# A change to a kernel

A Trainium2 kernel in raw Bass. Each change is traced through the code before it is run; then its result is given, and at the end why.

## The inputs

From the reference program:

~~~python
D_MODEL = 1024
BATCH = 1
SEQ = 512
DEPTH = 2
DEC_BATCH = 8
DEC_SEQ = 16
PAST_LEN = 256
CHUNK = 64
N_HEADS = 8
HEAD_DIM = 64
ATT_W = N_HEADS * HEAD_DIM
IDX_HEADS = 4
IDX_DIM = 64
TOPK_MAX = 256
CONV_W = 512
CONV_K = 3
D_FF = 2816
Q_BLOCK = 64
ROPE_THETA = 10000.0
EPS = 1e-6
NEG = -1e30
IDX_SCALE = (IDX_DIM ** -0.5) * (IDX_HEADS ** -0.5)
IN_SIZES = (ATT_W, ATT_W, ATT_W, IDX_HEADS * IDX_DIM, IDX_DIM, IDX_HEADS, CONV_W, CONV_W, CONV_W, 2 * D_MODEL)
W_IN_COLS = sum(IN_SIZES)
kernel_name = 'dsa_shortconv_macaron_stream_step'
_drawn_inputs = setup_inputs
def setup_inputs(seed: int = 0) -> dict:
    key = jax.random.key(seed)
    ks = jax.random.split(key, 20)
    f = jnp.float32
    def w(k, shape, fan_in):
        return jax.random.normal(k, shape, f) * (fan_in ** -0.5)
    def gain(k, shape):
        return 1.0 + 0.01 * jax.random.normal(k, shape, f)
    return {
        'x_prompt': jax.random.normal(ks[0], (BATCH, SEQ, D_MODEL), f),
        'x_sample': jax.random.normal(ks[1], (DEC_BATCH, DEC_SEQ, D_MODEL), f),
        'cache_k': jax.random.normal(ks[2], (DEPTH, DEC_BATCH, PAST_LEN, N_HEADS, HEAD_DIM), f),
        'cache_v': jax.random.normal(ks[3], (DEPTH, DEC_BATCH, PAST_LEN, N_HEADS, HEAD_DIM), f),
        'cache_kidx': jax.random.normal(ks[4], (DEPTH, DEC_BATCH, PAST_LEN, IDX_DIM), f),
        'state_conv': jax.random.normal(ks[5], (DEPTH, DEC_BATCH, CONV_K - 1, CONV_W), f),
        'ffn1_norm': gain(ks[6], (DEPTH, D_MODEL)),
        'ffn1_up': w(ks[7], (DEPTH, D_MODEL, 2 * D_FF), D_MODEL),
        'ffn1_down': w(ks[8], (DEPTH, D_FF, D_MODEL), D_FF),
        'mix_norm': gain(ks[9], (DEPTH, D_MODEL)),
        'w_in': w(ks[10], (DEPTH, D_MODEL, W_IN_COLS), D_MODEL),
        'conv_w': w(ks[11], (DEPTH, CONV_K, CONV_W), CONV_K),
        'w_branch': w(ks[12], (DEPTH, ATT_W + CONV_W, D_MODEL), ATT_W),
        'w_out': w(ks[13], (DEPTH, D_MODEL, D_MODEL), D_MODEL),
        'ffn2_norm': gain(ks[14], (DEPTH, D_MODEL)),
        'ffn2_up': w(ks[15], (DEPTH, D_MODEL, 2 * D_FF), D_MODEL),
        'ffn2_down': w(ks[16], (DEPTH, D_FF, D_MODEL), D_FF),
        'final_norm': gain(ks[17], (D_MODEL,)),
    }
def setup_inputs(seed=0):
    import zlib
    import numpy as np
    out = dict(_drawn_inputs(seed))
    spreads = {}
    factors = {'ffn1_norm': 4.025,
     'ffn2_norm': 51.784,
     'final_norm': 188.797,
     'mix_norm': 3.648,
     'cache_k': 3.185,
     'cache_v': 4.357}
    for name, (base, spread) in spreads.items():
        noise = np.random.default_rng([zlib.crc32(name.encode()), seed]).standard_normal(out[name].shape)
        drawn = base * np.exp(spread * noise) if base else spread * noise
        out[name] = __import__('jax').numpy.asarray(drawn.astype(out[name].dtype))
    for name, factor in factors.items():
        out[name] = (out[name] * factor).astype(out[name].dtype)
    return out
~~~

## The kernel

This version passes the check below. Parts that the changes do not touch are left out, as marked.

~~~python
from contextlib import ExitStack
import numpy as np
import concourse.bass as bass
from concourse import mybir
D_MODEL, SEQ, DEPTH, STREAMS, NEW, PAST = 1024, 512, 2, 8, 16, 256
HEADS, HD, ATT_W = 8, 64, 512
IDX_HEADS, CONV_W, D_FF = 4, 512, 2816
EPS = 1e-6
TOP_PROMPT = min(256, SEQ // 4)
TOP_STREAM = min(256, (PAST + NEW) // 4)
P = 128
T = SEQ + STREAMS * NEW
KEYS = PAST + NEW
HALF = T // 2
KB = D_MODEL // P
# ... lines 16 to 18 left out
AB = ATT_W // P
CB = CONV_W // P
PLAIN = 3
# ... lines 22 to 58 left out
FFN_TILES = 2 * PLAIN + KB
FFN_RES = 2 * PLAIN + KB
Q_AT, V_AT = 3, 3 + 2 * AB + 1
PROJ = V_AT + KB // 2 + 3 * CB
PROJ_RES = 3 + 2 * AB + 1 + 3 * CB
MIX_TILES = PROJ + 3 * KB + KB
FFN1_AT, MIX_AT, FFN2_AT = 0, FFN_TILES, FFN_TILES + MIX_TILES
# ... lines 66 to 68 left out
TILES = 2 * FFN_TILES + MIX_TILES
# ... lines 70 to 92 left out
assert GATE_AT % 2 == FFN_TILES % 2 == PLAIN * 2 % 2 == TILES % 2 == RESULTS % 2 == MIX_AT % 2 == MIX_RES % 2 == CONV_AT % 2 == CONV_RES % 2 == 0
EARLY_CONV = 6
HALF_TILES = (Q_AT, Q_AT + 1)
# ... lines 96 to 104 left out
SUM_ORDER = ((0, 1, 5), (2, 6, 3, 7, 4))
# ... lines 106 to 114 left out
F = mybir.dt.float32
R = mybir.dt.float32r
# ... lines 117 to 120 left out
def build(nc, wts, x_in, gains_in, cos_in, sin_in, ident_in, bmask_in, convw_in, state_in,
          kcache_in, vcache_in, kidx_in, y_out, k_out, v_out, ki_out, conv_out):
    ctx = ExitStack()
    with ctx:
# ... lines 125 to 132 left out
        def halves(ap):
            return ap.rearrange("p (a n) -> p a n", a=2)
# ... lines 135 to 139 left out
        w_raw, w_raw_at = new("w_raw", [P, 2, KB * P])
        w_hi, w_hi_at = new("w_hi", [P, 2, KB * P], R)
        w_lo, w_lo_at = new("w_lo", [P, 2, KB * P], R)
# ... lines 143 to 167 left out
        sq, sq_at = new("sq", [P, T])
        acc, acc_at = new("acc", [P, T])
# ... lines 170 to 206 left out
        last_a = at("last_a", [P, T], F, g_hi_at + 4 * T * PLAIN)
        last_b = at("last_b", [P, T], F, g_lo_at + 4 * T * PLAIN)
# ... lines 209 to 214 left out
        pair_hi = [halves(g_hi[:, 6 + c, :]) for c in range(2)] + [h_hi[:, 0:2, HALF:T]]
        pair_lo = [halves(g_lo[:, 6 + c, :]) for c in range(2)] + [h_lo[:, 0:2, HALF:T]]
# ... lines 217 to 229 left out
        gains, _ = new("gains", [P, (3 * DEPTH + 1) * KB])
# ... lines 231 to 245 left out
        bank = ctx.enter_context(nc.psum_tensor("bank", [P, 4, 512], F))
        logit_banks = [bank[:, 0, :], bank[:, 1, :]]
        turn_banks = [bank[:, 2, :], lin[1][:, 1, :]]
        value_banks = [lin[1][:, 0, :]] + [bank[:, i, :] for i in range(4)]
        out_banks = [bank[:, 3, :], lin[1][:, 0, :]]
        left = [bank[:, 0, 0:HALF], bank[:, 3, 0:HALF]]
        middle = [bank[:, 1, 0:HALF], lin[0][:, 0, 0:HALF]]
# ... lines 253 to 258 stand in the diff
        spread_out = bank[:, 0:4, 0:PART]
        def res(slot):
            return lin[slot][:, :, 0:HALF]
        class Signal:
            def __init__(self, name, per_layer, ahead=0):
                self.sem = ctx.enter_context(nc.semaphore(name))
                self.per_layer, self.ahead = per_layer, ahead
            def count(self, L, k):
                return L * self.per_layer + (k + self.ahead)
# ... lines 268 to 271 left out
        hi_ready = Signal("hi_ready", TILES)
        lo_ready = Signal("lo_ready", TILES)
        tile_done = Signal("tile_done", TILES)
        evacuated = Signal("evacuated", RESULTS, 2)
        silu_done = Signal("silu_done", 2 * PLAIN)
        silu_scaled = Signal("silu_scaled", 2 * (PLAIN - 1))
# ... lines 278 to 314 left out
        sq_done = Signal("sq_done", 3 * KB)
        acc_done = Signal("acc_done", 3 * KB)
# ... lines 317 to 398 left out
            return is_up(k) and JOBS[k][1] in WAITING
        def g_early(k):
            return g_wait[:, 0:HALF] if waiting(k) else tmp[:, 0, 0:HALF]
        def g_late(k):
            return g_wait[:, HALF:T] if waiting(k) else tmp[:, 0, HALF:T]
        def pairs_landed(L, q):
# ... lines 405 to 410 stand in the diff
        def _(sp):
            for j in range(KB):
                if j in (0, 2):
                    s = j // 2
                    sp.dma_start(w_raw[:, s, :], wts[s]).then_inc(raw_in[s], 16)
                sp.dma_start(x[:, j, :], x_in[:, j, :]).then_inc(x_landed[j], 16)
            for dst, src in ((ident[:, :], ident_in), (bmask_f[:, :], bmask_in)):
                sp.dma_start(dst, src).then_inc(consts_in, 16)
            def load(L, n, weight, after_odd=None, cols=KB * P):
                if after_odd is None:
                    sp.wait_ge(lo_ready.sem, lo_ready.count(L, n - 1))
                else:
                    pair_free(L, after_odd)
                sp.dma_start(w_raw[:, n % 2, 0:cols], wts[L * WEIGHTS + weight][:, 0:cols]).then_inc(raw_in[n % 2], 16)
# ... lines 425 to 439 left out
            def load_ffn(L, f, n0, w0):
                for n in range(2, 2 * PLAIN):
                    load(L, n0 + n, w0 + n)
                q, n1 = f * NJ, n0 + 2 * PLAIN
                for k in range(1, NJ):
                    if k == 1:
                        sp.wait_ge(lo_ready.sem, lo_ready.count(L, n1))
                    load_job(L, q + k, w0)
                for j in range(KB):
                    load(L, n1 + j, w0 + down_weight(SPLIT_GROUPS, j), after_odd=q + NJ - 2 if j < 2 else None, cols=LAST * P)
                    if j == 1 and f and L < DEPTH - 1:
                        pair_free(L, q + NJ - 1)
                        load_job(L + 1, 0, 0)
            for L in range(DEPTH):
                load_ffn(L, 0, FFN1_AT, 0)
                for n in range(MIX_TILES):
                    load(L, MIX_AT + n, FFN_WEIGHTS + n)
# ... lines 457 to 462 left out
                for n in range(2 if L < DEPTH - 1 else 0):
                    load(L, TILES + n, WEIGHTS + n)
        @block.gpsimd
        def _(pool):
            def low(L, k, i=0, half=None, tokens=None, alone=False, all_cols=KB * P):
                cols = slice(0, all_cols) if half is None else slice(half * KB * P // 2, (half + 1) * KB * P // 2)
                pool.wait_ge(hi_ready.sem, hi_ready.count(L, k + 1) + 2 * i)
# ... lines 470 to 472 left out
                ins = nc.gpsimd.tensor_tensor(w_lo[:, s, cols], w_raw[:, s, cols], w_hi[:, s, cols].bitcast(F),
                                              ALU.subtract)
                if half != 0 or alone:
                    ins.then_inc(lo_ready.sem, 1)
# ... lines 477 to 482 left out
            def weigh_past(L, ct):
                st, sc, first = state[:, ct, :, :], past[:, ct, :, :], past[:, CB, :, 0:1]
# ... lines 485 to 491 left out
                nc.gpsimd.tensor_tensor(first, st[:, :, 1:2], w[1], ALU.mult).then_inc(conv_past.sem, 1)
                pool.wait_ge(conv_past.sem, conv_past.count(L, 4 * ct + 2))
                nc.gpsimd.tensor_tensor(sc[:, :, 0:1], sc[:, :, 0:1], first, ALU.add).then_inc(conv_past.sem, 2)
            def convolve(L, ct, part_=None):
# ... lines 496 to 501 left out
                for out, src, after in {None: steps, 0: steps[:2], 1: steps[2:]}[part_]:
# ... lines 503 to 506 left out
                    nc.gpsimd.tensor_tensor(out, out, src, ALU.add).then_inc(conv_step.sem, 1)
# ... lines 508 to 511 left out
            def low_strip(L, q, name):
                block_ = {"A11": 0, "A12": 1, "A22": 3}[name]
                k = job(q)[1]
                cols = slice(0, width(k))
                pool.wait_ge(strip_hi_done[name].sem, strip_hi_done[name].count(L, q + 1))
                nc.gpsimd.tensor_tensor(strip_lo[name][:, cols], raw_pair[k % 2][:, block_, cols],
# ... lines 518 to 524 stand in the diff
                        low_strip(L, q + k + 1, "A11")
                    if k >= DVE_JOBS:
                        low_strip(L, q + k, "A22")
                    if DVE_JOBS <= k + 1 < NJ:
                        low_strip(L, q + k + 1, "A12")
                for k in range(KB):
# ... lines 531 to 537 stand in the diff
                        low(L, MIX_AT + k)
                with pool.Fori(0, (CONV_AT - MIX_AT - Q_AT - 3) // 2) as i:
                    for k in range(2):
                        low(L, MIX_AT + Q_AT + 3 + k, i)
                for k in range(3):
                    low(L, CONV_AT + k)
# ... lines 544 to 585 left out
        def _(pe):
            def passes(out, s, c, rhs_hi, rhs_lo, first, last):
                whi, wlo = w_hi[:, s, c * P:(c + 1) * P], w_lo[:, s, c * P:(c + 1) * P]
                for n, (w, a) in enumerate(((whi, rhs_hi), (whi, rhs_lo), (wlo, rhs_hi))):
                    for half in range(2):
                        ins = nc.tensor.matmul(out[:, half, :], w, a[:, half * HALF:(half + 1) * HALF],
                                               start=first and n == 0, stop=last and n == 2)
                return ins
            def linear(L, n, m, s, hi, lo, blocks=KB, before_last=None, out=None, after_block=None, frees_rows=False):
                out = res(s) if out is None else out
                pe.wait_ge(evacuated.sem, evacuated.count(L, m - 1))
                pe.wait_ge(lo_ready.sem, lo_ready.count(L, n + 1))
# ... lines 598 to 606 left out
            def first_linear(L, n, m, p):
                s = n % 2
                pe.wait_ge(evacuated.sem, evacuated.count(L, m - 1))
                pe.wait_ge(lo_ready.sem, lo_ready.count(L, n + 1))
# ... lines 611 to 616 left out
            def value_tile(L, j):
                n = MIX_AT + V_AT + j
                pe.wait_ge(lo_ready.sem, lo_ready.count(L, n + 1))
                for c in range(2):
                    w = [z[:, n % 2, c * ATT_W:(c + 1) * ATT_W] for z in (w_hi, w_lo)]
# ... lines 622 to 627 left out
            def sum_squares(L, p):
                pe.wait_ge(acc_done.sem, acc_done.count(L, p * KB))
                for g in range(4):
                    ins = nc.tensor.matmul(bank[32 * g:32 * g + 32, 2, 0:PART], ones[:, 0:1].to_broadcast([P, 32]),
                                           acc[:, g * PART:(g + 1) * PART], start=True, stop=True)
                ins.then_inc(sum_done.sem, 1)
            def sum_last_squares():
                for i, part_ in enumerate((acc, sq)):
                    if i == 0:
                        pe.wait_ge(acc_done.sem, acc_done.count(DEPTH - 1, 3 * KB - 1))
                    else:
                        pe.wait_ge(half_squared, 1)
                    for g in range(4):
                        if i == 1 and g == 2:
                            pe.wait_ge(sq_done.sem, sq_done.count(DEPTH - 1, 3 * KB))
                        ins = nc.tensor.matmul(bank[32 * g:32 * g + 32, 2, 0:PART], ones[:, 0:1].to_broadcast([P, 32]),
                                               part_[:, g * PART:(g + 1) * PART], start=i == 0, stop=i == 1)
                ins.then_inc(sum_done.sem, 1)
            def sum_first_squares(j):
# ... lines 647 to 650 left out
                first, last = SUM_ORDER[0][0], SUM_ORDER[-1][-1]
                for g in range(4):
                    ins = nc.tensor.matmul(bank[32 * g:32 * g + 32, 2, 0:PART], ones[:, 0:1].to_broadcast([P, 32]),
                                           squares[:, j, g * PART:(g + 1) * PART], start=j == first, stop=j == last)
                if j == last:
                    ins.then_inc(sum_done.sem, 1)
            def opening_pair():
                def half_products(s, w, a, c, first=False, last=False):
                    for half in range(2):
                        ins = nc.tensor.matmul(lin[s][:, half, 0:HALF], w[:, s, c * P:(c + 1) * P],
                                               a[:, c, half * HALF:(half + 1) * HALF], start=first, stop=last)
                    return ins
                for c in range(KB):
                    pe.wait_ge(h_hi_done.sem, h_hi_done.count(0, c + 1 - KB))
                    if c == 0:
                        pe.wait_ge(hi_ready.sem, hi_ready.count(0, 1))
                    half_products(0, w_hi, h_hi, c, first=c == 0)
                    if 2 <= c < BOTH_TILES:
                        half_products(1, w_hi, h_hi, c)
                    pe.wait_ge(h_ready.sem, h_ready.count(0, c + 1 - KB))
                    half_products(0, w_hi, h_lo, c)
                    if 2 <= c < BOTH_TILES:
                        half_products(1, w_hi, h_lo, c)
                    if c == 1:
                        pe.wait_ge(hi_ready.sem, hi_ready.count(0, 2))
                        for b in range(2):
                            half_products(1, w_hi, h_hi, b, first=b == 0)
                            half_products(1, w_hi, h_lo, b)
                    for j in SUM_ORDER[c - 3] if 3 <= c < 3 + len(SUM_ORDER) else ():
                        sum_first_squares(j)
                for s in range(2):
                    for c in range(BOTH_TILES, KB) if s else ():
                        half_products(s, w_hi, h_hi, c)
                        half_products(s, w_hi, h_lo, c)
                    pe.wait_ge(lo_ready.sem, lo_ready.count(0, s + 1))
                    for c in range(KB):
                        ins = half_products(s, w_lo, h_hi, c, last=c == KB - 1)
# ... lines 688 to 690 left out
            def spread_r(L, p):
                pe.wait_ge(newton.sem, newton.count(L, 5 * p))
                for g in range(4):
                    rows = slice(32 * g, 32 * g + 32)
                    ins = nc.tensor.matmul(bank[:, g, 0:PART], pick[rows, 0:1].to_broadcast([32, P]),
# ... lines 696 to 819 left out
            def ffn(L, f, n0, m0):
# ... lines 821 to 828 left out
                n0, m0 = n0 + 2 * PLAIN, m0 + 2 * PLAIN
                jobs(L, f, q, m0)
                for s, c in [(0, c) for c in range(LAST - 1)] + [(1, 0), (0, LAST - 1)] + [(1, c) for c in range(1, LAST)]:
                    if c == 0:
                        pe.wait_ge(evacuated.sem, evacuated.count(L, m0 + s - 1))
                        pe.wait_ge(lo_ready.sem, lo_ready.count(L, n0 + s + 1))
# ... lines 835 to 839 left out
                n0, m0 = n0 + 2, m0 + 2
                with pe.Fori(0, KB // 2 - 1) as i:
                    for s in range(2):
                        pe.wait_ge(evacuated.sem, evacuated.count(L, m0 + s - 1 + 2 * i))
                        pe.wait_ge(lo_ready.sem, lo_ready.count(L, n0 + s + 1 + 2 * i))
# ... lines 845 to 943 left out
            for _ in range(WARM_UP):
                nc.tensor.matmul(bank[:, 3, :], ones[:, 0:1].to_broadcast([P, P]), ones[:, 0:1].to_broadcast([P, 512]),
                                 start=True, stop=True)
            for L in range(DEPTH):
                ffn(L, 0, FFN1_AT, 0)
                first_linear(L, MIX_AT, MIX_RES, 1)
                n, m = MIX_AT + 1, MIX_RES + 1
# ... lines 951 to 965 left out
                for part_ in range(2):
                    pe.wait_ge(lo_ready.sem, lo_ready.count(L, n + 1))
# ... lines 968 to 976 left out
                for t in range(TT):
                    nc.tensor.matmul(bank[:, 3, t:t + 1], r[0:1, t * P:(t + 1) * P], ones[0:1, 0:1],
                                     start=True, stop=True)
                for t in range(TT):
                    ins = nc.tensor.transpose(bank[:, 2, IDX_HEADS * t:IDX_HEADS * (t + 1)],
# ... lines 982 to 1002 left out
                for step in range(NU + 3):
# ... lines 1004 to 1009 left out
                    def piece(tile, c):
                        n, m = CONV_AT + EARLY_CONV + tile, CONV_RES + EARLY_CONV + tile
                        if c == 0:
                            pe.wait_ge(evacuated.sem, evacuated.count(L, m if tile else m - 1))
                            pe.wait_ge(lo_ready.sem, lo_ready.count(L, n + 1))
# ... lines 1015 to 1026 left out
                with pe.Fori(0, KB // 2) as jj:
                    pe.wait_ge(evacuated.sem, evacuated.count(L, GATE_RES))
                    for j2 in range(2):
                        for s in range(2):
# ... lines 1031 to 1034 left out
                            pe.wait_ge(lo_ready.sem, lo_ready.count(L, GATE_AT + 1 + 3 * j2 + s + 6 * jj))
# ... lines 1036 to 1040 left out
                        pe.wait_ge(lo_ready.sem, lo_ready.count(L, GATE_AT + 3 + 3 * j2 + 6 * jj))
                        pe.wait_ge(mixed.sem, mixed.count(L, 3 * j2 + 6 * jj))
                        for part_ in range(2):
                            for c in range(AB):
                                b = part_ * AB + c
                                ins = passes(bank[:, 2 * part_:2 * part_ + 2, 0:HALF], ring, b,
# ... lines 1047 to 1057 left out
            spread_r(DEPTH, 0)
        @block.scalar
        def _(act):
            def split(L, k, i=0, step=2, cols=KB * P):
                s = k % 2
                act.wait_ge(tile_done.sem, L * TILES + (k - 1) + (step * i))
                act.wait_ge(raw_in[s], L * (8 * TILES) + 16 * (k // 2 + 1) + (8 * step) * i)
                nc.scalar.activation(w_hi[:, s, 0:cols], w_raw[:, s, 0:cols], ACT.Copy).then_inc(hi_ready.sem, 1)
            def norm_block(L, p, j):
# ... lines 1067 to 1080 stand in the diff
            def closing(L, n0, m0, p, next_q=None, cols=KB * P):
                for j in range(KB):
                    more = (L, p) != (DEPTH - 1, 3) or j + 2 < KB
                    if j < KB - 1 and more and not (j == 0 and p == 2):
                        split(L, n0 + j + 2, cols=cols if j + 2 < KB else KB * P)
                    if (L, p, j) == (DEPTH - 1, 3, KB - 1):
# ... lines 1087 to 1096 left out
                if more:
                    split(L, n0 + KB + 1)
# ... lines 1099 to 1158 left out
            def keep_g(L, q):
# ... lines 1160 to 1167 left out
                else:
                    nc.scalar.activation(pair_hi[half_block(p)[2]], halves(tmp[:, 0, :]), ACT.Copy).then_inc(g_hi_done.sem, 1)
# ... lines 1170 to 1187 left out
            def first_job(L, f, q, n, m):
# ... lines 1189 to 1213 left out
                keep_first_half(L, f, PLAIN - 1, last_a[:, 0:HALF], last_a[:, HALF:T])
# ... lines 1215 to 1264 left out
            def ffn(L, f, n0, m0):
# ... lines 1266 to 1279 left out
                n0, m0 = n0 + 2 * PLAIN, m0 + 2 * PLAIN
# ... lines 1281 to 1287 left out
            def relu(L, u):
# ... lines 1289 to 1292 left out
                nc.scalar.activation(prob[:, u % 2, 0:n], bank[:, u % 4, 0:n], ACT.Relu).then_inc(relu_done.sem, 1)
# ... lines 1294 to 1364 left out
            def first_split(s):
                act.wait_ge(raw_in[s], 16)
                nc.scalar.activation(w_hi[:, s, :], w_raw[:, s, :], ACT.Copy).then_inc(hi_ready.sem, 1)
# ... lines 1368 to 1371 left out
            def first_square(j):
                nc.scalar.activation(squares[:, j, :], x[:, j, :], ACT.Square).then_inc(first_squares, 1)
# ... lines 1374 to 1385 left out
            for L in range(DEPTH):
# ... lines 1387 to 1393 left out
                def swap_halves():
# ... lines 1395 to 1401 left out
                    for quarter in range(4):
                        to, from_ = 32 * (quarter ^ 1), 32 * (quarter % 2 if ki else quarter)
                        ins = nc.scalar.activation(halves(tmp[to:to + 32, turns % 2, :]), src[from_:from_ + 32],
                                                   ACT.Copy, scale=scale)
                    if ki:
                        nc.scalar.activation(halves(wiT[64:64 + IDX_HEADS, :]), src[64:64 + IDX_HEADS],
# ... lines 1408 to 1437 left out
                def turn_of(n):
                    if n == MIX_AT + 2:
                        qi_hi(L, 0)
                    if n == MIX_AT + 4:
                        act.wait_ge(roped.sem, roped.count(L, 3))
                        nc.scalar.activation(ki_hi[:, :], kiT[:, :], ACT.Copy).then_inc(idx_hi.sem, 1)
                    if n == MIX_AT + Q_AT + 2:
# ... lines 1445 to 1451 left out
                    if n == MIX_AT + Q_AT + 3:
# ... lines 1453 to 1460 left out
                for what in (["rope"] * 3 + ["half", "rope"] + ["rope"] * (2 * AB - 1) + ["v"] * (KB // 2)
                             + ["conv"] * EARLY_CONV):
                    turn_of(n)
                    if n == MIX_AT + V_AT:
# ... lines 1465 to 1475 left out
                    if n not in (MIX_AT + Q_AT + 2, CONV_AT + EARLY_CONV - 1):
                        split(L, n + 2, cols=KB * P // 2 if n + 2 - MIX_AT in HALF_TILES else KB * P)
                    if what == "rope":
                        swap_halves()
                    if n == MIX_AT + 3:
# ... lines 1481 to 1487 left out
                    if n == MIX_AT + V_AT + KB // 2:
# ... lines 1489 to 1543 left out
        def _(dve):
            def leave(L, n, m, s, out, scaled_by, factor=None):
                dve.wait_ge(tile_done.sem, tile_done.count(L, n + 1))
                if factor is None:
                    ins = nc.vector.tensor_tensor(halves(out), res(s), halves(scaled_by), ALU.mult)
                else:
                    ins = nc.vector.scalar_tensor_tensor(out=halves(out), in0=res(s), scalar=factor,
                                                         in1=halves(scaled_by), op0=ALU.mult, op1=ALU.mult)
                ins.then_inc(evacuated.sem, 1)
            def arm(norm):
                nc.vector.memset(acc[:, :], 0.0)
                nc.vector.tensor_copy(gain[:, :], gains[:, bass.ds(norm * KB, KB)]).then_inc(armed.sem, 1)
            def lo_block(L, p, j):
                dve.wait_ge(h_hi_done.sem, h_hi_done.count(L, (p - 1) * KB + j + 1))
                nc.vector.scalar_tensor_tensor(out=h_lo[:, j, :], in0=x[:, j, :], scalar=gain[:, j:j + 1],
                                               in1=h_hi[:, j, :].bitcast(F), op0=ALU.mult,
                                               op1=ALU.subtract).then_inc(h_ready.sem, 1)
            def norm_block(L, p, j):
                if (L, p) == (DEPTH - 1, 3):
                    if j == KB - 1:
                        return
# ... lines 1565 to 1571 stand in the diff
                nc.vector.tensor_scalar(mean, bank[:, 2, 0:PART], 1.0 / D_MODEL, EPS,
                                        ALU.mult, ALU.add).then_inc(mean_done.sem, 1)
                dve.wait_ge(root_done.sem, root_done.count(L, p))
                nc.vector.reciprocal(root_inv, root_).then_inc(newton.sem, 1)
                dve.wait_ge(newton.sem, newton.count(L, k + 1))
                nc.vector.scalar_tensor_tensor(out=step_, in0=root_inv, scalar=-0.5, in1=root_inv,
                                               op0=ALU.mult, op1=ALU.mult).then_inc(newton.sem, 1)
                dve.wait_ge(newton.sem, newton.count(L, k + 2))
                nc.vector.tensor_tensor(step_, step_, mean, ALU.mult).then_inc(newton.sem, 1)
                dve.wait_ge(newton.sem, newton.count(L, k + 3))
                nc.vector.scalar_tensor_tensor(out=root_inv, in0=step_, scalar=1.5, in1=root_inv,
                                               op0=ALU.add, op1=ALU.mult).then_inc(newton.sem, 2)
# ... lines 1584 to 1589 stand in the diff
                def add_row(j):
                    dve.wait_ge(tile_done.sem, tile_done.count(L, n0 + j + 1))
                    if (L, p, j) == (DEPTH - 1, 3, KB - 1):
                        for half, signal in enumerate((half_left, evacuated.sem)):
                            cols = slice(half * HALF, (half + 1) * HALF)
                            nc.vector.scalar_tensor_tensor(out=x[:, j, cols], in0=res((m0 + j) % 2)[:, half, :],
                                                           scalar=factor, in1=x[:, j, cols], op0=ALU.mult,
                                                           op1=ALU.add).then_inc(signal, 1)
                    else:
                        nc.vector.scalar_tensor_tensor(out=halves(x[:, j, :]), in0=res((m0 + j) % 2), scalar=factor,
                                                       in1=halves(x[:, j, :]), op0=ALU.mult,
                                                       op1=ALU.add).then_inc(evacuated.sem, 1)
                add_row(0)
                for j in range(KB):
# ... lines 1604 to 1609 stand in the diff
                    if next_q and j == KB - 6:
                        add_strips(*next_q, "S1")
                        add_strips(*next_q, "S2")
                    if next_q and j == KB - 5:
                        add_strips(*next_q, "S3")
                        first_fourth(*next_q)
# ... lines 1616 to 1621 left out
            def add_strips(L, q, name):
# ... lines 1623 to 1626 left out
                if name == "S1":
# ... lines 1628 to 1631 left out
                    out, a, b, op = S1_, raw_[:, 2, cols], raw_[:, 3, cols], ALU.add
                elif name == "S2":
# ... lines 1634 to 1636 left out
                    out, a, b, op = S2_, S1_, raw_[:, 0, cols], ALU.subtract
                elif name == "S3":
                    out, a, b, op = raw_[:, 2, cols], raw_[:, 0, cols], raw_[:, 2, cols], ALU.subtract
                else:
                    dve.wait_ge(strip_ready["S2"].sem, strip_ready["S2"].count(L, q + 1))
                    out, a, b, op = S2_, raw_[:, 1, cols], S2_, ALU.subtract
                nc.vector.tensor_tensor(out, a, b, op).then_inc(sums_done[name].sem, 1)
            def lo_strip(L, q, name):
# ... lines 1645 to 1650 left out
                nc.vector.tensor_tensor(strip_lo[name][:, cols], src, strip_hi[name][:, cols].bitcast(F),
                                        ALU.subtract).then_inc(strip_ready[name].sem, 1)
            def add_m1(L, f, q):
                dve.wait_ge(first_m1_kept.sem, first_m1_kept.count(L, f + 1))
                dve.wait_ge(product_done["M6"].sem, product_done["M6"].count(L, q + 1))
                nc.vector.tensor_tensor(middle[0], middle[0], first_m1, ALU.add).then_inc(m1_in_middle.sem, 1)
            def c22(L, q):
# ... lines 1658 to 1662 left out
                nc.vector.tensor_tensor(tmp[:, 1, HALF:T], right[k % 2], u_two, ALU.add).then_inc(c22_out.sem, 1)
            def c12(L, q):
# ... lines 1665 to 1668 left out
                nc.vector.tensor_tensor(g_late(k), right[k % 2], u_one[k % 2], ALU.add).then_inc(c12_out.sem, 1)
# ... lines 1670 to 1680 left out
            def add_to_x(source, k, row, late, signal):
                j = 2 * JOBS[k][1] + row
                out = x[:, j, HALF:T] if late else x[:, j, 0:HALF]
                nc.vector.scalar_tensor_tensor(out=out, in0=source, scalar=0.5, in1=out, op0=ALU.mult,
                                               op1=ALU.add).then_inc(signal.sem, 1)
# ... lines 1686 to 1711 left out
            def lo_first_half(L, f, p, early, late):
                c = half_block(p)[2]
                nc.vector.tensor_tensor(g_sums[c][:, G_AT["T1"], :], late, early, ALU.subtract)
                dve.wait_ge(g_hi_done.sem, g_hi_done.count(L, f * FB + p + 1))
                nc.vector.tensor_tensor(b11_lo[c], early, b11_hi[c].bitcast(F), ALU.subtract).then_inc(g_ready.sem, 1)
            def add_second_half(L, q):
# ... lines 1718 to 1720 left out
                n, first = g_block(f, p), of_block(group, 0, c)
# ... lines 1722 to 1724 left out
                dve.wait_ge(g_ready.sem, g_ready.count(L, f * FB + first + 1))
                nc.vector.tensor_tensor(t2, late, t1, ALU.subtract).then_inc(g_summed.sem, 1)
                nc.vector.tensor_tensor(t3, late, t3, ALU.subtract)
                dve.wait_ge(g_summed.sem, g_summed.count(L, 2 * n + 1))
                nc.vector.tensor_tensor(t4, early, t2, ALU.subtract).then_inc(g_summed.sem, 1)
            def lo_pair(L, q):
# ... lines 1731 to 1734 left out
                nc.vector.tensor_tensor(pair_lo[c], halves(tmp[:, 0, :]), pair_hi[c].bitcast(F),
                                        ALU.subtract).then_inc(g_ready.sem, 1)
            def lo_g_sums(L, q):
# ... lines 1738 to 1741 left out
                nc.vector.tensor_tensor(g_sums_lo[c][:, :, :], g_sums[c][:, :, :], g_sums_hi[c][:, :, :].bitcast(F),
                                        ALU.subtract).then_inc(g_sums_ready.sem, 1)
            def second_half(k):
                return is_up(k) and JOBS[k][1] < LAST_AT and half_block(JOBS[k][1])[1] == 1
            def lo_g(L, q):
# ... lines 1747 to 1749 left out
                if p >= LAST_AT:
                    slot = p - LAST_AT
                    dve.wait_ge(g_hi_done.sem, g_hi_done.count(L, f * FB + p + 1))
                    nc.vector.tensor_tensor(last_lo[slot], src, last_hi[slot].bitcast(F), ALU.subtract).then_inc(g_ready.sem, 1)
# ... lines 1754 to 1760 left out
            def lo_tokens(L, f, k):
# ... lines 1762 to 1764 left out
                nc.vector.tensor_tensor(h_lo[at_], h_scaled[rows][:, :, cols], h_hi[at_].bitcast(F),
                                        ALU.subtract).then_inc(B_ready.sem, 1)
            def first_fourth(L, q):
                dve.wait_ge(sums_done["S2"].sem, sums_done["S2"].count(L, q + 1))
                nc.vector.tensor_tensor(S4_sum[:, :], raw_pair[0][:, 1, :], S2_sum(0),
                                        ALU.subtract).then_inc(sums_done["S4"].sem, 1)
            def first_fourth_lo(L, q):
                dve.wait_ge(strip_hi_done["S4"].sem, strip_hi_done["S4"].count(L, q + 1))
                nc.vector.tensor_tensor(strip_lo["S4"][:, :], S4_sum[:, :], strip_hi["S4"][:, :].bitcast(F),
                                        ALU.subtract).then_inc(strip_ready["S4"].sem, 1)
            def lo_last(L, f):
                dve.wait_ge(last_made.sem, last_made.count(L, f + 1))
                lo_first_half(L, f, PLAIN - 1, last_a[:, 0:HALF], last_a[:, HALF:T])
            def first_job(L, f, q, n):
# ... lines 1779 to 1803 left out
                dve.wait_ge(silu_done.sem, silu_done.count(L, (f + 1) * PLAIN))
# ... lines 1805 to 1893 left out
            def add_tokens(L, f, name):
# ... lines 1895 to 1903 left out
                a, b = {"T1": (one[:, :, late], one[:, :, early]), "T3": (two[:, :, late], one[:, :, late]),
                        "T2": (two[:, :, late], T_sum["T1"][:, :, :]),
                        "T4": (two[:, :, early], T_sum["T2"][:, :, :])}[name]
                nc.vector.tensor_tensor(T_sum[name][:, :, :], a, b, ALU.subtract).then_inc(T_summed.sem, 1)
            def lo_sums(L, f, name):
                k = ("T1", "T2", "T3", "T4").index(name)
# ... lines 1910 to 1921 stand in the diff
                dve.wait_ge(r_ready.sem, r_ready.count(L, (0, 2)[f]))
                nc.vector.memset(waited[:, 0:1], 0.0)
                if L == f == 0:
                    add_strips(L, q, "S2")
                for k in range(PLAIN - 1):
                    leave(L, n0 + 2 * k, m0, 0, tmp[:, 0, :], r[:, :])
# ... lines 1928 to 1930 left out
                    if k == 1:
                        add_tokens(L, f, "T1")
                        lo_weights(L, n0 + 4)
                        add_tokens(L, f, "T2")
                    dve.wait_ge(silu_done.sem, silu_done.count(L, f * PLAIN + k + 1))
                    nc.vector.tensor_tensor(quarters(tmp[:, 1, :]), quarters(tmp[:, 1, :]), spread_out,
                                            ALU.mult).then_inc(silu_scaled.sem, 1)
                    dve.wait_ge(silu_scaled.sem, silu_scaled.count(L, f * (PLAIN - 1) + k + 1))
                    leave(L, n0 + 2 * k + 1, m0, 1, tmp[:, 2, :], tmp[:, 1, :])
                    if k == 0:
                        for c in range(4, 6):
                            scale_tokens(L, f, c)
                        lo_weights(L, n0 + 3)
                        for c in range(6, 8):
                            scale_tokens(L, f, c)
                    if k == 1:
                        add_tokens(L, f, "T3")
                        lo_weights(L, n0 + 5)
# ... lines 1949 to 1959 left out
                n0, m0 = n0 + 2 * PLAIN, m0 + 2 * PLAIN
                jobs(L, f, q, n0)
                closing(L, n0, m0, (1, 3)[f], 0.5, (L + 1, 0) if f and L < DEPTH - 1 else None)
# ... lines 1963 to 1967 left out
            def add_head(L, u):
# ... lines 1969 to 1972 left out
                if h == 0:
                    ins = nc.vector.tensor_scalar(scores_of(t), part_, weight, 0.0, ALU.mult, ALU.add)
                else:
                    dve.wait_ge(idx_added.sem, idx_added.count(L, u))
                    ins = nc.vector.scalar_tensor_tensor(out=scores_of(t), in0=part_, scalar=weight,
                                                         in1=scores_of(t), op0=ALU.mult, op1=ALU.add)
# ... lines 1979 to 2012 left out
            def rope_result(L, m, out, turns, factor, between):
# ... lines 2014 to 2018 left out
                x_, o_, c_ = res(m % 2)[rows], halves(out[rows, :]), halves(cos_t[rows, :])
# ... lines 2020 to 2024 left out
                if turns == 2:
                    ins = nc.vector.tensor_tensor(halves(out[64:P, :]), x_, c_, ALU.mult)
# ... lines 2027 to 2034 left out
                nc.vector.tensor_tensor(out, out, other, ALU.add).then_inc(roped.sem, 1)
            def row_max(L, u):
# ... lines 2037 to 2043 left out
                nc.vector.tensor_tensor_reduce(probs[u % 3][:, 0:n], logit_banks[u % 2][:, 0:n], mask, -1.0, 3.0e38,
                                               ALU.add, ALU.min,
# ... lines 2046 to 2076 left out
            def pT_lo(L, u):
# ... lines 2078 to 2080 left out
                nc.vector.tensor_tensor(pT[a][:, 0:nb, 1, h % 2, :],
                                        turn_banks[u % 2][:, 0:nb * P].rearrange("p (c q) -> p c q", q=P),
                                        pT[a][:, 0:nb, 0, h % 2, :].bitcast(F), ALU.subtract).then_inc(pT_split.sem, 1)
# ... lines 2084 to 2087 left out
            def lo_q(L, pair):
                dve.wait_ge(kq_hi.sem, kq_hi.count(L, pair + 1))
                nc.vector.tensor_tensor(q_lo[:, pair, 0:SEQ], qT[:, pair, 0:SEQ], q_hi[pair % 2][:, :].bitcast(F),
                                        ALU.subtract).then_inc(kq_split.sem, 1)
            def lo_v(L, pair):
                cols = slice(pair * P, (pair + 1) * P)
                dve.wait_ge(v_hi_done.sem, v_hi_done.count(L, pair + 1))
                nc.vector.tensor_tensor(v_lo[:, 0:4, cols], v_sb[:, 0:4, cols], v_hi[pair % 2][:, :, :].bitcast(F),
                                        ALU.subtract).then_inc(v_split.sem, 1)
# ... lines 2097 to 2119 left out
            for L in range(DEPTH):
# ... lines 2121 to 2155 left out
                nc.vector.tensor_tensor(ki_lo[:, :], kiT[:, :], ki_hi[:, :].bitcast(F),
                                        ALU.subtract).then_inc(idx_split.sem, 1)
                def take_wi():
                    dve.wait_ge(turned_wi.sem, turned_wi.count(L, 1))
                    nc.vector.tensor_copy(r_tok[:, :], bank[:, 3, 0:TT]).then_inc(r_turned.sem, 1)
# ... lines 2161 to 2179 left out
                nc.vector.tensor_tensor(own, own, bmask[:, :], ALU.add).then_inc(scores_ready.sem, 1)
# ... lines 2181 to 2221 left out
                def conv_lo(ct):
                    dve.wait_ge(o_conv_hi.sem, o_conv_hi.count(L, ct + 1))
                    nc.vector.tensor_tensor(g_lo[:, AB + ct, :], tmp[:, 2, :], g_hi[:, AB + ct, :].bitcast(F),
                                            ALU.subtract).then_inc(o_conv_lo.sem, 1)
# ... lines 2226 to 2266 left out
                for c in range(AB):
                    dve.wait_ge(o_att_hi.sem, o_att_hi.count(L, c + 1))
                    nc.vector.tensor_tensor(g_lo[:, c, :], qT[:, c, :], g_hi[:, c, :].bitcast(F),
                                            ALU.subtract).then_inc(o_att_lo.sem, 1)
                with dve.Fori(0, KB // 2) as jj:
                    for j2 in range(2):
# ... lines 2273 to 2281 left out
                        nc.vector.tensor_tensor(tmp[:, 2, :], tmp[:, 0, :], tmp[:, 1, :], ALU.add).then_inc(mixed.sem, 1)
                        dve.wait_ge(m_hi_done.sem, m_hi_done.count(L, j2 + 1 + 2 * jj))
                        nc.vector.tensor_tensor(m_lo[:, 2 * jj + j2, :], tmp[:, 2, :],
                                                m_hi[:, 2 * jj + j2, :].bitcast(F), ALU.subtract).then_inc(m_ready.sem, 1)
                closing(L, OUT_AT, OUT_RES, 2, 1.0, (L, NJ))
                ffn(L, 1, FFN2_AT, FFN2_RES)
            dve.wait_ge(spread_done.sem, spread_done.count(DEPTH, 0))
# ... lines 2289 to 2325 left out
    for L in range(DEPTH):
# ... lines 2327 to 2355 left out
    for L in range(DEPTH):
# ... lines 2357 to 2388 left out
        args.append(nc.dram_tensor(name, v_.shape, F, kind="ExternalInput").ap())
    for name, shape in outs.items():
        args.append(nc.dram_tensor(name, shape, F, kind="ExternalOutput").ap())
# ... lines 2392 to 2404 left out
~~~

## The check

Each version is built for the chip and then run in the instruction-level simulator with its race detector on. The run must end, and the outputs must be finite and agree with the reference within bounds. A version can fail by a data race, a semaphore race, a deadlock, NaN or inf, wrong values, a read of memory that it has not written, or a refusal by the build. The simulator fills memory that was never written with NaN and refuses most reads of bytes that still belong to an earlier tile.

## Change 1, to the kernel above

~~~diff
--- before.py
+++ after.py
@@ -253,6 +253,10 @@
         right = [bank[:, 2, 0:HALF], lin[0][:, 1, 0:HALF]]
         def S2_sum(i):
             return lin[1][:, i % 2, :] if i else S2_first[:, :]
+        def square(L, p, j):
+            if (L, p, j) == (DEPTH - 1, 3, KB - 1):
+                return halves(sq[:, :])
+            return bank[:, 2 * (j % 2):2 * (j % 2) + 2, 0:HALF]
         def quarters(ap):
             return ap.rearrange("p (a n) -> p a n", a=4)
         mean, root_, step_, root_inv = [tmp[:, 2, i * PART:(i + 1) * PART] for i in range(4)]
@@ -405,6 +409,8 @@
             f, k = job(q)
             side = k % 2
             return pair_in[side].sem, pair_in[side].count(L, 32 * (f * ((NJ + 1 - side) // 2) + k // 2 + 1))
+        def opens_stage(L, p):
+            return p == 1 or (p == 3 and L < DEPTH - 1)
         block = ctx.enter_context(nc.Block())
         NCONST = 2
         @block.sync
@@ -518,7 +524,10 @@
                                         strip_hi[name][:, cols].bitcast(F), ALU.subtract).then_inc(strip_ready[name].sem, 1)
             def ffn(L, f, n0):
                 n, q = n0 + 2 * PLAIN, f * NJ
-                for k in range(n0, n0 + PLAIN):
+                first = n0 + (L > 0 and f == 0)
+                if first > n0:
+                    pool.wait_ge(lo_ready.sem, lo_ready.count(L, first))
+                for k in range(first, n0 + PLAIN):
                     low(L, k, tokens=(2, KB)[k] if L == f == 0 and k < 2 else None)
                 for k in range(NJ):
                     if DVE_JOBS <= k + 1 < NJ:
@@ -531,7 +540,8 @@
                     low(L, n + k, all_cols=LAST * P)
             for L in range(DEPTH):
                 ffn(L, 0, FFN1_AT)
-                for k in range(Q_AT + 3):
+                pool.wait_ge(lo_ready.sem, lo_ready.count(L, MIX_AT + 1))
+                for k in range(1, Q_AT + 3):
                     if k in HALF_TILES:
                         low(L, MIX_AT + k, half=0, alone=True)
                     else:
@@ -1067,14 +1077,14 @@
                 if (L, p) != (DEPTH - 1, 3):
                     nc.scalar.activation(h_hi[:, j, :], x[:, j, :], ACT.Copy,
                                          scale=gain[:, j:j + 1]).then_inc(h_hi_done.sem, 1)
-                if j:
-                    act.wait_ge(acc_done.sem, acc_done.count(L, (p - 1) * KB + j))
+                if j > 1:
+                    act.wait_ge(acc_done.sem, acc_done.count(L, (p - 1) * KB + j - 1))
                 if (L, p, j) == (DEPTH - 1, 3, KB - 1):
                     nc.scalar.activation(sq[:, 0:HALF], x[:, j, 0:HALF], ACT.Square).then_inc(half_squared, 1)
                     act.wait_ge(evacuated.sem, evacuated.count(L, RESULTS))
                     nc.scalar.activation(sq[:, HALF:T], x[:, j, HALF:T], ACT.Square).then_inc(sq_done.sem, 1)
                 else:
-                    nc.scalar.activation(sq[:, :], x[:, j, :], ACT.Square).then_inc(sq_done.sem, 1)
+                    nc.scalar.activation(square(L, p, j), halves(x[:, j, :]), ACT.Square).then_inc(sq_done.sem, 1)
             def root(L, p):
                 act.wait_ge(mean_done.sem, mean_done.count(L, p))
                 nc.scalar.activation(root_, mean, ACT.Sqrt).then_inc(root_done.sem, 1)
@@ -1565,7 +1575,9 @@
                 else:
                     lo_block(L, p, j)
                 dve.wait_ge(sq_done.sem, sq_done.count(L, (p - 1) * KB + j + 1))
-                nc.vector.tensor_tensor(acc[:, :], acc[:, :], sq[:, :], ALU.add).then_inc(acc_done.sem, 1)
+                if j:
+                    dve.wait_ge(acc_done.sem, acc_done.count(L, (p - 1) * KB + j))
+                nc.vector.tensor_tensor(halves(acc[:, :]), square(L, p, j), halves(acc[:, :]), ALU.add).then_inc(acc_done.sem, 1)
             def reciprocal_root(L, p):
                 k = 5 * (p - 1)
                 dve.wait_ge(sum_done.sem, sum_done.count(L, p))
@@ -1584,6 +1596,12 @@
             def take_r(L, p):
                 dve.wait_ge(spread_done.sem, spread_done.count(L, p))
                 nc.vector.tensor_copy(quarters(r[:, :]), spread_out).then_inc(r_ready.sem, 1)
+            def lo_weights(L, n):
+                s = n % 2
+                dve.wait_ge(lo_ready.sem, lo_ready.count(L, n))
+                dve.wait_ge(hi_ready.sem, hi_ready.count(L, n + 1))
+                nc.vector.tensor_tensor(w_lo[:, s, :], w_raw[:, s, :], w_hi[:, s, :].bitcast(F),
+                                        ALU.subtract).then_inc(lo_ready.sem, 1)
             def closing(L, n0, m0, p, factor, next_q=None):
                 arm(3 * L + p)
                 dve.wait_ge(armed.sem, armed.count(L, p))
@@ -1604,6 +1622,8 @@
                     last = j == KB - 2
                     if j + 1 < KB and not last:
                         add_row(j + 1)
+                    if last and opens_stage(L, p):
+                        lo_weights(L, n0 + KB)
                     norm_block(L, p, j)
                     if last:
                         add_row(j + 1)
@@ -1910,12 +1930,6 @@
                 dve.wait_ge(T_hi_done.sem, T_hi_done.count(L, 4 * f + k + 1))
                 nc.vector.tensor_tensor(T_lo[name][:, :, :], T_sum[name][:, :, :], T_hi[name][:, :, :].bitcast(F),
                                         ALU.subtract).then_inc(T_ready.sem, 1)
-            def lo_weights(L, n):
-                s = n % 2
-                dve.wait_ge(lo_ready.sem, lo_ready.count(L, n))
-                dve.wait_ge(hi_ready.sem, hi_ready.count(L, n + 1))
-                nc.vector.tensor_tensor(w_lo[:, s, :], w_raw[:, s, :], w_hi[:, s, :].bitcast(F),
-                                        ALU.subtract).then_inc(lo_ready.sem, 1)
             def ffn(L, f, n0, m0):
                 q = f * NJ
                 take_r(L, (0, 2)[f])
~~~

### Trace

1. Hunks in order.
 - `square(L, p, j)`: a [P, 2, 320] view. Even j gives PSUM `bank` 0-1 and odd j banks 2-3. The very last block gives `halves(sq)`.
 - `opens_stage`: true for p=1, and for p=3 when L=0.
 - Pool `ffn`: for L>0, f=0 it skips tile 0 and waits on `lo_ready`.
 - Pool mixer: skips `MIX_AT` and waits for `lo_ready` at `MIX_AT + 1`.
 - ACT `norm_block`: the `acc_done` wait is one block weaker, and the squares go to PSUM.
 - DVE `norm_block`: new `acc_done` wait, with the add reading PSUM.
 - `lo_weights` moves above `closing`, which calls it at j=6. Its old definition is removed.

2. Shapes and operands. T = 512+128 = 640 and HALF = 320. `bank[:, 0:2, 0:HALF]` is [P,2,320] fp32, 1280 bytes in each of two banks. `halves(x[:, j, :])` and `halves(acc[:, :])` are both [P,2,320]. ACT writes fp32 to PSUM, which the Trainium skill's PSUM page permits. The DVE add has one PSUM input, `square(L, p, j)`, and one SBUF input, `acc`, so it stays within that page's limit of one PSUM tensor input. The output is SBUF. All operands are legal.

3. Can ACT overwrite a square before it is added? ACT block j>1 waits `acc_done.count(L, (p - 1) * KB + j - 1)`.
 - j=2, p=1: waits for 1, so add 0 has finished reading banks 0-1.
 - j=5: waits for 4, so add 3 has finished with banks 2-3.
 - j=7: waits for 6, so add 5 is done.
 While ACT writes pair j%2, DVE can only be reading the other pair: add j cannot start until `sq_done` reaches j+1, and add j-2 is over. No bank is shared. That closes both the overwrite and the collision.

4. Is the accumulator chain still ordered on DVE? Formerly `sq_done` implied the preceding add. With the weaker ACT wait it no longer does for j=1 to 6, but `if j: dve.wait_ge(acc_done.sem, ... + j)` supplies it: j=1 waits for 1 and j=7 waits for 7. For j=0, `dve.wait_ge(armed.sem, armed.count(L, p))` in `closing` follows the memset of `acc`; `armed` is incremented by the copy behind that memset on the same engine. That pair is unchanged, and the first add also waits for the square.

5. Blocks 0 and 1 carry no `acc_done` wait. Who used the four banks before? In the FFN, `left`, `middle[0]` and `right[0]` lie in banks 0-3. PE writes them in `jobs(L, f, q, m0)`, before the first closing tile. The skill's tensor engine page states that matmuls complete in program order, so `tile_done` for row 0 lies after every product. The DVE readers (`c22`, `c12`, `add_m1`, `gate_early`, `add_to_x`) are in DVE's `jobs`, ahead of `add_row(0)`. `add_row(0)` itself increments `evacuated`. The lines of ACT's `closing` are partly omitted, but its `norm_block` reads `x[:, j, :]` for `h_hi`, whose row has to be evacuated first. Thus block 0 follows the products and their reads. `spread_out` is read earlier still, by `silu_scaled` work in the plain tiles.

6. The same question for p=2. The gate loop writes `bank[:, 2 * part_:2 * part_ + 2, 0:HALF]`. Its results reach `tmp`, are summed there, then split into `m_hi` and `m_lo`. The output tiles need `m_lo`, so row 0 of OUT follows the last gate bank read. Lines 2273 to 2281 are omitted, but the sum that increments `mixed` comes after them on DVE. No printed line leaves a bank reader behind `m_ready`.

7. Does PE write `bank` while squares are live? Closing tiles write `res(s)`, which is `lin`. `sum_squares` writes bank 2 after `acc_done.count(L, p * KB)`, which is all eight adds. `spread_r` comes after `newton`, later still. These close.

8. The final norm, L=1, p=3. Squares 0..6 go to PSUM and 7 goes to `sq`. `sum_last_squares` waits `3 * KB - 1` = 23 within the layer, so adds 0..6 are complete and bank 2's last square (j=5) has been read. Square 6 is in banks 0-1 and also read. The first half of block 7 writes `sq[:, 0:HALF]`; nobody reads `sq` in this closing before it, so the weaker wait costs nothing. PE reads it after `half_squared`, and the second half after `sq_done.count(DEPTH - 1, 3 * KB)`. DVE returns at j=7, so it never reads `square` there. Written before read: closed.

9. Moved tile index. FFN1: n0 = 6, `n0 + KB` = 14 = FFN_TILES = `MIX_AT`. FFN2: n0 = FFN2_AT+6, plus 8 = TILES, which is tile 0 of the next layer since `count(L, TILES)` equals `count(L + 1, 0)`. Pool skips precisely these two cases: `range(1, Q_AT + 3)` for each L, and `first = n0 + 1` for L=1, f=0. Each tile is incremented once.

10. Increment order on `lo_ready`. For tile 14 DVE waits `lo_ready` ≥ 14, then increments to 15. Pool waits for 15 before tile 15. Pool's tile 13 supplies the 14th increment. At the layer boundary DVE waits TILES, raises it to TILES+1, and Pool waits `count(1, 1)`, the same value. No wait can be met by a rival's increment.

11. Buffers of the new `lo_weights`. It writes `w_lo[:, 0, :]`, which tile 12 used. ACT's `split` of 14 waits `tile_done` ≥ 13 (tiles 0..12), then increments `hi_ready` to 15, which DVE awaits. So PE has left the slot. `w_raw[:, 0]` is reloaded for tile 16 only at `lo_ready` ≥ 15, after DVE's read. `w_hi[:, 0]` for tile 16 is overwritten after `tile_done` ≥ 15, and tile 14 itself needs `lo_ready` 15. ACT splits tile 14 at j=6 with `cols if j + 2 < KB else KB * P`; 8<8 is false, so all 1024 columns are valid.

12. Could DVE's wait at j=6 close a cycle? It comes after `add_row(6)` (issued at j=5) and before `norm_block(6)`. It needs ACT's split at j=6, reached after ACT `norm_block(5)`, which needs acc count 4; DVE has already issued adds 0..5. The split needs tile 12 done, needing evacuations through row 5 at most, already issued, and raw tile 14, loaded at `lo_ready` ≥ 13. DVE also needs Pool's tile 13, which needs the split at ACT j=5. Pool's own new wait lies after that tile. Row 7 is added only after `norm_block(6)`, but tile 12 does not need it. No cycle.

13. Scope: `lo_weights` is defined before `closing` in the same DVE function, and the later callers in `ffn` still see it. `square` and `opens_stage` are defined before the engine blocks.

14. Weighing. The riskiest new access is ACT's square into `bank` while DVE adds and PE runs the closing tiles. It is closed by the `acc_done` wait of j-1, by the alternation of pairs, and by `sum_squares` waiting for all eight adds. The shifted weight tile is closed by the matching `lo_ready` waits. What remains rests on omitted bank readers; no printed line makes a fault. The forecast is a pass.

Verdict before the run: it passes the check (chance of passing: 86 in 100).

### Result

The version passed the check. It also gave the right result on a Trainium2 chip.

## Why change 1 passed

A near version failed with a data race:

~~~text
RaceCondition: Single-core race (core 0)
READ(acc_87) without proper synchronization with prior op WRITE(acc_87) which is DVE instruction #542, but this READ is only synchronized with DVE instructions through #540.
Prior Instruction I-28119 : DVE TensorTensor wait:S[sq_done]>=1 out=[dt.float32@acc_87_set:[[640, 128], [1, 640]]] in=[dt.float32@bank_set:[[2048, 128], [512, 2], [1, 320]], dt.float32@acc_87_set:[[640, 128], [1, 640]]] op=AluOpType.add  update:S[acc_done]++1
[cut]
~~~

From that version to this one:

~~~diff
--- before.py
+++ after.py
@@ -1576,4 +1576,6 @@
                     lo_block(L, p, j)
                 dve.wait_ge(sq_done.sem, sq_done.count(L, (p - 1) * KB + j + 1))
+                if j:
+                    dve.wait_ge(acc_done.sem, acc_done.count(L, (p - 1) * KB + j))
                 nc.vector.tensor_tensor(halves(acc[:, :]), square(L, p, j), halves(acc[:, :]), ALU.add).then_inc(acc_done.sem, 1)
             def reciprocal_root(L, p):
~~~

The place most easily broken was the running sum in `acc`. In the old code ACT waited for `acc_done` of the preceding add before it wrote the single `sq`, so DVE's wait on `sq_done` also implied that add. The change relaxes this to `if j > 1` with count `j - 1`: square 1 needs no add finished, and by this wait square j only adds 0 to j-2. So for j=1 to 6 `sq_done` no longer orders add j after add j-1, which writes the `acc` that add j reads.

`dve.wait_ge(acc_done.sem, acc_done.count(L, (p - 1) * KB + j))` restores that edge. The near version lacks only this wait and its `if j:`. Its message names the prior write as the add with `S[sq_done]>=1`, which is block 0 of the first closing, instruction #542, and says the read is synchronized only through #540. The reader, cut from the message, is likely block 1's add.

The deciding rule is in the Trainium skill's VectorE page: the DRAIN does not make a same-engine read-after-write safe, and a semaphore does. The message enforces the same.

The PSUM squares hold because ACT's weaker wait covers add j-2, the last reader of that bank pair, and `sum_squares` waits for all eight adds. The shifted weight tile holds by the `lo_ready` counts: 14 before DVE's increment, 15 before Pool's next tile.

The trace in hindsight. The forecast was right. Step 4 decided it: it found that the weaker ACT wait no longer implies the preceding add and that the new DVE wait supplies the order, with 1 at j=1 and 7 at j=7; the near version's race confirms the need. Step 3 closed the reuse of the bank pairs, and steps 9 to 12 the moved tile; recounted, 14, 15, 23 and 1024 agree with the code. Steps 5 and 6 rested on left-out lines: those of ACT's `closing` and the gate loop's bank readers. The simulator pass settles those doubts for the checker, and the chip gave the right result as well.

To carry over. When a single buffer becomes a pair and the producer's wait is relaxed by one step, check whether that wait also ordered the consumer's own accumulator from one VectorE instruction to the next; if so, and nothing else orders the two, the consumer needs its own semaphore wait or an explicit drain.
